# A change to a kernel

A Trainium2 kernel in raw Bass. Each change is traced through the code before it is run; then its result is given, and at the end why.

## The inputs

From the reference program:

~~~python
D_MODEL = 1024
BATCH = 1
SEQ = 512
DEPTH = 1
MEM_LEN = 256
ATTN_HEADS = 16
ATTN_KV_HEADS = 4
HEAD_DIM = 64
WINDOW = 128
BLOCK = 128
SSD_EXPAND = 2
D_INNER = SSD_EXPAND * D_MODEL
SSD_HEAD_DIM = 64
SSD_HEADS = D_INNER // SSD_HEAD_DIM
SSD_GROUPS = 8
D_STATE = 128
CONV_K = 5
CHUNK = 128
X_HEADS = 4
X_HEAD_DIM = 128
D_FF = 4 * D_MODEL
EPS = 1e-6
Q_W = ATTN_HEADS * HEAD_DIM
KV_W = ATTN_KV_HEADS * HEAD_DIM
BC_W = SSD_GROUPS * D_STATE
XBC_W = D_INNER + 2 * BC_W
DT_W = 2 * SSD_HEADS
GATE_W = 2 * D_MODEL
OFF_K = Q_W
OFF_V = OFF_K + KV_W
OFF_Z = OFF_V + KV_W
OFF_XBC = OFF_Z + D_INNER
OFF_DT = OFF_XBC + XBC_W
OFF_GATE = OFF_DT + DT_W
D_IN_PROJ = OFF_GATE + GATE_W
CHUNK_2 = 64
ROPE_THETA = 10000.0
A_HEADS = 8
A_DK = 64
A_DV = 64
CONV_K_2 = 4
B_HEADS = 8
B_KV_HEADS = 2
B_HD = 64
IDX_HEADS = 8
IDX_HD = 64
TOPK_MAX = 256
N_GROUPS = 4
EXPERTS_PER_GROUP = 4
N_EXPERTS = N_GROUPS * EXPERTS_PER_GROUP
TOPK_IN_GROUP = 2
D_EXPERT = 256
A_QK_W = A_HEADS * A_DK
def setup_inputs(seed=0):
    out = dict(first_inputs(seed))
    for name, value in second_inputs(seed + 1).items():
        if name != "x":
            out[name + "_2"] = value
    return out
def setup_inputs(seed=0):
    import zlib
    import numpy as np
    out = dict(_drawn_inputs(seed))
    spreads = {}
    factors = {'attn_sink': 7.432,
     'conv_b': 2.708,
     'd_skip': 3.666,
     'norm_cross': 5.583,
     'norm_mem': 5.48,
     'b_gate_2': 5.098,
     'a_norm_g_2': 3.445,
     'b_router_group_2': 27.217,
     'b_router_expert_2': 12.046,
     'final_norm_g_2': 8.0,
     'norm_ffn': 3.907,
     'norm2_g_2': 3.138}
    for name, (base, spread) in spreads.items():
        noise = np.random.default_rng([zlib.crc32(name.encode()), seed]).standard_normal(out[name].shape)
        drawn = base * np.exp(spread * noise) if base else spread * noise
        out[name] = jnp.asarray(drawn.astype(out[name].dtype))
    for name, factor in factors.items():
        out[name] = (out[name] * factor).astype(out[name].dtype)
    return out
~~~

## The kernel

This version passes the check below. Parts that the changes do not touch are left out, as marked.

~~~python
from contextlib import ExitStack
import numpy as np
import concourse.bass as bass
from concourse import mybir
ALU = mybir.AluOpType
ACT = mybir.ActivationFunctionType
F32 = mybir.dt.float32
I32 = mybir.dt.int32
F32R = mybir.dt.float32r
AX = mybir.AxisListType
P = 128
T = 512
NT = T // P
D = 1024
DC = D // P
BANK = 512
EPS = 1e-6
WIDE = 256
NEG = -1e30
MEM = 256
HEADS, KV_HEADS, HD = 16, 4, 64
D_INNER, SSD_HEADS, GROUPS, D_STATE, TAPS = 2048, 32, 8, 128, 5
GH = SSD_HEADS // GROUPS
GW = D_INNER // GROUPS
X_HEADS, XD = 4, 128
D_FF = 4096
OFF_K = HEADS * HD
OFF_V = OFF_K + KV_HEADS * HD
OFF_Z = OFF_V + KV_HEADS * HD
OFF_XBC = OFF_Z + D_INNER
OFF_DT = OFF_XBC + D_INNER + 2 * GROUPS * D_STATE
OFF_GATE = OFF_DT + 2 * SSD_HEADS
AH, AD, TAPS_2 = 8, 64, 4
BH, BKV = 8, 2
# ... lines 35 to 47 left out
    def __init__(self, tensor):
        self.hi, self.lo = tensor[:, 0], tensor[:, 1]
    def shaped(self, chunks, n):
        part = Pair.__new__(Pair)
        part.hi, part.lo = (t.rearrange("p a b -> p (a b)")[:, 0:chunks * n].rearrange("p (a b) -> p a b", a=chunks)
                            for t in (self.hi, self.lo))
        return part
class Core:
    def __init__(self, nc, ctx):
        self.nc, self.ctx = nc, ctx
        self.ps = ctx.enter_context(nc.psum_tensor("ps", [P, 8, BANK], F32))
        self.ring = ctx.enter_context(nc.sbuf_tensor("ring", [P, 2, 4096], F32))
# ... lines 60 to 62 left out
        self.top = 0
        self.pairs = 0
        self.landed = [self.semaphore(f"raw_weights_landed_{s}") for s in range(Project.RAW)]
        self.raw_count = [0] * Project.RAW
        self.hi_made = self.semaphore("weights_hi_made")
        self.split = self.semaphore("weights_split")
        self.pair_hi = self.semaphore("activation_hi_made")
        self.pair_made = self.semaphore("activation_split")
        self.unit_ready = self.semaphore("product_ready")
        self.unit_stored = {e: self.semaphore(f"product_stored_{e}") for e in ("act", "dve")}
        self.followed = self.semaphore("product_followed")
        self.slots = self.units = self.chunks = self.follows = 0
        self.stored = {"act": 0, "dve": 0}
        self.fence = {e: self.semaphore(f"stage_done_{e}") for e in ("pe", "act", "dve", "pool")}
    def semaphore(self, name):
        return self.ctx.enter_context(self.nc.semaphore(name))
    def take_pair(self, chunks, n):
        size = 2 * chunks * n
        self.top = -(-self.top // 8) * 8
        assert self.top + size <= self.arena_size, (self.top, size)
        t = self.nc.alloc_sbuf_tensor_at(f"pair_{self.pairs}", [P, 2, chunks, n], F32R,
                                         offset=self.arena_at + 4 * self.top)
# ... lines 85 to 90 stand in the diff
        v = self.arena[:, self.top:self.top + n]
        self.top += n
        if len(shape) == 2:
            v = v.rearrange("p (a b) -> p a b", a=shape[0])
        elif len(shape) == 3:
            v = v.rearrange("p (a b c) -> p a b c", a=shape[0], b=shape[1])
        elif len(shape) == 4:
            v = v.rearrange("p (a b c d) -> p a b c d", a=shape[0], b=shape[1], c=shape[2])
        return v
    def finish(self, eng, name):
        eng.drain().then_inc(self.fence[name], 1)
    def begin(self, eng, stage):
        if stage:
            for other in self.fence.values():
                eng.wait_ge(other, stage)
def product(nc, out, lhs, rhs, start, stop):
    nc.tensor.matmul(out, lhs[1], rhs[0], start=start, stop=False)
    nc.tensor.matmul(out, lhs[0], rhs[1], start=False, stop=False)
# ... lines 109 to 127 stand in the diff
        chunks = follows = 0
        self.slot0, self.unit0, self.stored0 = core.slots, core.units, dict(core.stored)
        if start:
            core.chunks += start[2]
        self.chunk0, self.follow0, self.landed0 = core.chunks, core.follows, list(core.raw_count)
        for j in jobs:
            for i in range(j.slots):
                first = len(self.units)
                step = dict(j=j, i=i, first=first, needs=dict(count) if j.needs and i == 0 else None,
# ... lines 137 to 145 left out
        self.count, self.chunks, self.follows = count, chunks, follows
# ... lines 147 to 152 left out
        core.chunks += repeat * chunks
        core.follows += repeat * follows
# ... lines 155 to 160 stand in the diff
        with eng.Fori(0, self.repeat) as r:
# ... lines 162 to 166 left out
    def sync(self, sp):
        core = self.core
        if self.slot0:
            sp.wait_ge(core.split, self.slot0)
        if self.repeat == 1:
# ... lines 172 to 178 stand in the diff
            self.rounds(sp, lambda r: [self.load(sp, k, r) for k in range(self.n)])
# ... lines 180 to 192 left out
    def split_hi(self, act, k, r):
        core, n = self.core, self.width(k)
        par = k % self.RAW
        act.wait_ge(core.landed[par], self.landed0[par] + 16 * (k // self.RAW + 1) + 16 // self.RAW * self.n * r)
        act.activation(self.pair.hi[:, k % 2, 0:n], self.raw(k)[:, 0:n], ACT.Copy).then_inc(core.hi_made, 1)
    def split_lo(self, dve, k, r):
        core, n = self.core, self.width(k)
# ... lines 200 to 228 left out
    def source_lo(self, dve, k, r):
        if k < self.n and self.plan[k]["source"]:
            step = self.plan[k]
# ... lines 232 to 236 left out
    def multiply(self, pe, k, r):
        core, nc = self.core, self.core.nc
        step = self.plan[k]
        j, first = step["j"], step["first"]
        pe.wait_ge(core.split, self.slot0 + k + 1 + r * self.n)
        self.wait_needs(pe, step, r)
        w = [t[:, k % 2, 0:j.kc * j.cols].rearrange("p (k n) -> p k n", k=j.kc) for t in (self.pair.hi, self.pair.lo)]
        a = (j.act.hi, j.act.lo)
        for u in range(j.per_slot):
            m = first + u
            bank = m % self.BANKS
            if m >= self.BANKS or self.repeat > 1:
# ... lines 249 to 252 left out
                pe.wait_ge(core.unit_stored[e], self.stored0[e] + c + r * self.count[e])
                if f > 0:
                    pe.wait_ge(core.followed, self.follow0 + f + r * self.follows)
                else:
                    assert not self.units[m - self.BANKS][2] or m < self.BANKS and self.repeat == 1
# ... lines 258 to 263 stand in the diff
                    mm = product(nc, core.ps[0:width, bank, 0:j.nt], [x[:, c, u * P:u * P + width] for x in w],
                                 [x[:, c, 0:j.nt] for x in a], **flags)
# ... lines 266 to 277 stand in the diff
                    e, c, _ = self.units[m - j.per_slot]
                    eng.wait_ge(core.unit_stored[e], self.stored0[e] + c + r * self.count[e])
                j.store(eng, i, u, core.ps[:, m % self.BANKS, :], r).then_inc(core.unit_stored[name], 1)
            elif j.follow:
                eng.wait_ge(core.unit_stored["act"], self.stored0["act"] + self.units[m][1] + r * self.count["act"])
                j.follow(eng, i, u, r).then_inc(core.followed, 1)
        if k + 2 < self.n or self.repeat > 1:
            if name == "act":
                eng.wait_ge(core.unit_ready, self.unit0 + first + j.per_slot + r * len(self.units))
# ... lines 287 to 289 left out
        if k + 1 < self.n and self.plan[k + 1]["source"]:
            if name == "act":
                eng.wait_ge(core.unit_ready, self.unit0 + first + j.per_slot + r * len(self.units))
# ... lines 293 to 295 left out
    def scalar(self, act):
        self.split_hi(act, 0, 0)
        assert not (self.plan[0]["source"] and self.repeat > 1)
        self.start_hi(act)
# ... lines 300 to 305 stand in the diff
        self.start_lo(dve)
# ... lines 307 to 316 stand in the diff
def columns_of(w, kc, width, base=0, row0=0):
    view = w.rearrange("(k p) n -> p k n", p=P)
    return lambda i, r: view[:, row0:row0 + kc, base + i * width:base + (i + 1) * width]
def feature_norm(core, stage, src, gain, dst, nt=T):
    nc, ps = core.nc, core.ps
    mark = core.top
    sq = core.take(DC, nt)
    v, r, a = core.take(nt), core.take(nt), core.take(nt)
    core.top = mark
    squares, summed, var_ready, root_ready = core.norm_sems
    k = core.norms
    core.norms += 1
    def scalar(act):
        for c in range(DC):
            act.activation(sq[:, c, :], src[:, c, :], ACT.Square).then_inc(squares, 1)
        act.wait_ge(var_ready, k + 1)
        act.activation(r, v, ACT.Sqrt).then_inc(root_ready, 1)
    def tensor(pe):
        for c in range(DC):
            pe.wait_ge(squares, DC * k + c + 1)
            mm = nc.tensor.matmul(ps[:, 4, 0:nt], core.ones, sq[:, c, :], start=c == 0, stop=c == DC - 1)
        mm.then_inc(summed, 1)
    def vector(dve):
        dve.wait_ge(summed, k + 1)
        dve.tensor_scalar(v, ps[:, 4, 0:nt], 1.0 / D, EPS, ALU.mult, ALU.add).then_inc(var_ready, 1)
        dve.wait_ge(root_ready, k + 1)
        newton_rsqrt(core, dve, v, r, a)
        for c in range(DC):
# ... lines 345 to 350 stand in the diff
    dve.tensor_tensor(a, r, r, ALU.mult)
    dve.drain()
    dve.tensor_tensor(a, a, v, ALU.mult)
    dve.drain()
    dve.tensor_scalar(a, a, -0.5, 1.5, ALU.mult, ALU.add)
    dve.drain()
    dve.tensor_tensor(r, r, a, ALU.mult)
    dve.drain()
def mixer_kernel(nc, IN, out, debug):
    with ExitStack() as ctx:
        core = Core(nc, ctx)
        ps = core.ps
# ... lines 363 to 368 stand in the diff
        PROWS = 3
        rows = core.take(PROWS, P)
        cols = core.take(PROWS * P)
        col = {}
        pieces, at = [], 0
        for name, n in (("norm_mix", 8), ("norm_cross", 8), ("norm_mem", 8), ("norm_ffn", 8), ("norm_final", 8),
# ... lines 375 to 381 left out
            done = 0
            while done < n:
                m = min(n - done, P - at % P)
                pieces.append((rows[at % P:at % P + m, at // P, :], flat[done:done + m, :]))
                done, at = done + m, at + m
        assert at <= PROWS * P
        x_at = core.top
        xT = core.take(DC, T)
        hT = core.take(DC, T)
# ... lines 391 to 398 left out
        def stage_load():
            mark = core.top
# ... lines 401 to 419 left out
            def vector(dve):
                dve.memset(rows, 0.0).then_inc(s_prow, 1)
                for c in range(DC // 2):
                    dve.wait_ge(s_turned, c + 1)
                    dve.tensor_copy(xT[:, c, :], ps[:, c, :]).then_inc(s_copied, 1)
                dve.wait_ge(s_turned, DC + 1)
                dve.tensor_copy(cols, ps[:, 0, 0:PROWS * P]).then_inc(s_made, 1)
            def scalar(act):
                for c in range(DC // 2, DC):
                    act.wait_ge(s_turned, c + 1)
                    act.activation(xT[:, c, :], ps[:, c, :], ACT.Copy)
            def tensor(pe):
# ... lines 432 to 437 left out
                pe.wait_ge(s_small, 16 * len(pieces))
# ... lines 439 to 443 left out
        s_turned_to = sem("activations_turned")
        turns = [0]
        def turn(src, dst, chunks, nt=T):
            base = turns[0]
            turns[0] += chunks
            def tensor(pe):
                for c in range(chunks):
                    for t in range(nt // P):
                        mm = nc.tensor.transpose(ps[:, c, t * P:(t + 1) * P], src[:, t, c * P:(c + 1) * P], core.ident)
                    mm.then_inc(s_turned_to, 1)
            def vector(dve):
                for c in range(chunks):
# ... lines 456 to 474 stand in the diff
            return lambda eng, i, u, acc, r: eng.tensor_tensor(dst[:, i * per_slot + u, :], acc,
                                                               dst[:, i * per_slot + u, :], ALU.add)
        def gate_store(dst, bias=None):
            def store(eng, i, u, acc, r):
                m = i * 2 + u
                return eng.activation(dst[:, m, :], acc, ACT.Sigmoid, bias=0.0 if bias is None else bias[:, m:m + 1])
            return store
        def times_store(dst, gate, per_slot=2):
# ... lines 483 to 486 left out
        def add_times_store(dst, gate, scratch, per_slot=2, wait=None):
            def store(eng, i, u, acc, r):
                m = i * per_slot + u
                if wait:
                    eng.wait_ge(*wait)
                eng.tensor_tensor(scratch[:, u % 2, :], acc, gate[:, m, :], ALU.mult)
                eng.drain()
                return eng.tensor_tensor(dst[:, m, :], dst[:, m, :], scratch[:, u % 2, :], ALU.add)
            return store
        def broadcast(src, n):
# ... lines 497 to 502 stand in the diff
            kd = core.take(KV_HEADS, T)
            v = core.take(NT, KV_HEADS * HD)
            W = 3 * P
            dist = core.take(W)
            dist2 = core.take(W)
            sink = core.take(HEADS)
            above = core.top
            attn = core.take(NT, D)
# ... lines 511 to 516 stand in the diff
                for half in range(2):
                    for copy in range(2):
                        ins = eng.activation(kd[64 * copy:64 * copy + 64, 2 * u + half, :],
                                             acc[64 * half:64 * half + 64, :], ACT.Copy)
                return ins
# ... lines 522 to 536 stand in the diff
             out_stored) = mix_sems
            first_sp = first["sp"]
            def sync(sp):
                sp.dma_start(sink, broadcast(IN["attn_sink"], HEADS)).then_inc(s_sink, 16)
                first_sp(sp)
            first["sp"] = sync
            def pool(gp):
# ... lines 544 to 549 left out
                gp.affine_select(out=dist2, in_=dist2, compare_op=ALU.is_ge, fill=1e32, base=2 * P,
                                 pattern=[[-1, W]], channel_multiplier=1)
# ... lines 552 to 643 stand in the diff
                dve.tensor_scalar(a, x, -1.0, None, ALU.mult)
# ... lines 645 to 666 left out
            def scalar(act):
                act.wait_ge(r0, base + 1)
                act.activation(u, u, ACT.Exp).then_inc(r1, 1)
            return vector, scalar
        ssdT = None
        def stages_ssd():
            mark = core.top
# ... lines 674 to 676 left out
            H = SSD_HEADS
# ... lines 678 to 681 left out
            whole = core.take(2, NT, H)
            bias, alog = core.take(2, H), core.take(2, H)
# ... lines 684 to 689 left out
            s_par, sp0, sp1, s_a, s_exp, s_a_ready, s_sums = (
# ... lines 691 to 701 stand in the diff
            def sync(sp):
                core.begin(sp, before)
# ... lines 704 to 711 stand in the diff
                for c in range(NT):
# ... lines 713 to 722 left out
                                                       in1=alog[:, d, :], op0=ALU.mult, op1=ALU.mult)
# ... lines 724 to 732 stand in the diff
                soft_a(act)
                act.wait_ge(s_sums, 1)
                flat = lambda t: t.rearrange("p d c h -> p (d c h)")
# ... lines 736 to 744 stand in the diff
                for bank, masks in ((0, (LE, GE)), (1, (core.ones, core.ones)), (2, (GT, LT))):
# ... lines 746 to 1119 left out
            def ssd_pool(gp):
                with gp.Fori(0, GROUPS) as g:
                    def steps(n):
# ... lines 1123 to 1145 left out
                    ins.then_inc(diag_done, 1)
# ... lines 1147 to 1175 stand in the diff
            memT = core.take(DC, MEM)
# ... lines 1177 to 1180 left out
            pr, pt = core.take(3, MEM), core.take(2, MEM)
            U = X_HEADS * NT
            shift, total, den = (core.take(U) for _ in range(3))
            above = core.top
            mt = core.take(MT, D)
            s_mem, normed = sem("memory_landed"), sem("cross_probs_normed")
            (scores_ready, scores_read, shift_ready, probs_ready, probs_turned, turned_copied, out_ready,
             out_stored) = mix_sems
            U0 = HEADS * NT
            before = len(stages)
# ... lines 1191 to 1284 left out
        ROUNDS = 4
# ... lines 1286 to 1359 left out
            def scalar(act):
                act.wait_ge(pads, 1)
                first_act(act)
            first["act"] = scalar
            first_dve = first["dve"]
            def vector(dve):
                dve.memset(up[:, :, 0:PAD], 0.0).then_inc(pads, 1)
                first_dve(dve)
# ... lines 1368 to 1877 left out
            def vector(dve):
                first_dve(dve)
                angle_vector(dve)
# ... lines 1881 to 2074 left out
        def stages_moe():
# ... lines 2076 to 2247 left out
            yield Project(core, weights, [j for e in range(PER) for j in expert(e)] +
                               [down(IN["w_exp_down_2"][0].rearrange("e f n -> (e f) n"), expT)],
                               repeat=ROUNDS, start=(hP, hT, DC)).programs()
        def stages_store():
            mark = core.top
# ... lines 2253 to 2256 left out
            def tensor(pe):
                for c in range(DC):
                    for t in range(NT):
                        mm = nc.tensor.transpose(ps[:, c, t * P:(t + 1) * P], hT[:, c, t * P:(t + 1) * P], core.ident)
                    mm.then_inc(f_turned, 1)
            def vector(dve):
                for c in range(0, DC, 2):
                    dve.wait_ge(f_turned, c + 1)
                    dve.tensor_copy(final[:, :, c * P:(c + 1) * P], ps[:, c, :].rearrange("p (t n) -> p t n", t=NT))
            def scalar(act):
                for c in range(1, DC, 2):
                    act.wait_ge(f_turned, c + 1)
                    act.activation(final[:, :, c * P:(c + 1) * P], ps[:, c, :].rearrange("p (t n) -> p t n", t=NT),
                                   ACT.Copy)
            yield dict(pe=tensor, dve=vector, act=scalar)
            before = len(stages)
# ... lines 2273 to 2277 left out
            yield dict(sp=sync)
# ... lines 2279 to 2299 stand in the diff
        for st in stages_ssd():
            run(st)
        core.top = mark2 = core.top - DC * T
# ... lines 2303 to 2312 left out
        core.top = mark2
        for st in stages_moe():
            run(st)
        core.top = mark2
# ... lines 2317 to 2359 left out
    arrays, IN = {}, {}
# ... lines 2361 to 2363 left out
        IN[name] = nc.dram_tensor(f"in_{name}", a.shape, mybir.dt.from_np(a.dtype), kind="ExternalInput").ap()
# ... lines 2365 to 2372 left out
~~~

## The check

Each version is built for the chip and then run in the instruction-level simulator with its race detector on. The run must end, and the outputs must be finite and agree with the reference within bounds. A version can fail by a data race, a semaphore race, a deadlock, NaN or inf, wrong values, a read of memory that it has not written, or a refusal by the build. The simulator fills memory that was never written with NaN and refuses most reads of bytes that still belong to an earlier tile.

## Change 1, to the kernel above

~~~diff
--- before.py
+++ after.py
@@ -85,6 +85,11 @@
         self.pairs += 1
         self.top += size
         return Pair(t)
+    def pair_at(self, at, chunks, n):
+        top, self.top = self.top, at
+        pair = self.take_pair(chunks, n)
+        self.top = top
+        return pair
     def take(self, *shape):
         n = int(np.prod(shape))
         assert self.top + n <= self.arena_size, (self.top, n)
@@ -109,19 +114,28 @@
     return nc.tensor.matmul(out, lhs[0], rhs[0], start=False, stop=stop)
 class Job:
     def __init__(self, kind, weights, act, kc, cols, slots, store, on="act", nt=T, needs=False, source=None,
-                 follow=None, with_last=False):
+                 follow=None, with_last=False, fresh=None):
         self.kind, self.weights, self.act, self.kc, self.cols = kind, weights, act, kc, cols
         self.slots, self.store, self.on, self.nt, self.needs = slots, store, on, nt, needs
-        self.source, self.follow, self.with_last = source, follow, with_last
+        self.source, self.follow, self.with_last, self.fresh = source, follow, with_last, fresh
         self.per_slot = -(-cols // P) if kind == "features" else nt // P
         assert kc * cols <= Project.SLOT
         assert not follow or on == "act"
+class Beside:
+    def __init__(self, steps, **engines):
+        self.steps, self.engines = steps, engines
+        self.done = dict.fromkeys(engines, 0)
+    def upto(self, name, eng, n):
+        while name in self.engines and self.done[name] < min(n, self.steps):
+            self.engines[name](eng, self.done[name])
+            self.done[name] += 1
 class Project:
     BANKS = 4
     SLOT = 2048
     RAW = 4
-    def __init__(self, core, weights, jobs, repeat=1, start=None, params=None):
+    def __init__(self, core, weights, jobs, repeat=1, start=None, params=None, lead=None, beside=None, between_loads=None):
         self.core, self.repeat, self.pair, self.start = core, repeat, weights, start
+        self.lead, self.beside, self.between_loads = lead or {}, beside, between_loads
         self.plan, self.units = [], []
         self.params = params
         count = {"act": 0, "dve": 0}
@@ -155,6 +169,15 @@
         for e in count:
             core.stored[e] += repeat * count[e]
         assert repeat == 1 or (self.n % self.RAW == 0 and len(self.units) % self.BANKS == 0)
+        assert not beside or repeat == 1
+        self.pieces = sum(p["j"].per_slot * p["j"].kc for p in self.plan)
+    def steps_by(self, pieces):
+        return -(-self.beside.steps * pieces // self.pieces)
+    def aside(self, name, eng, pieces):
+        if self.beside:
+            self.beside.upto(name, eng, self.steps_by(pieces))
+    def pieces_before(self, k, u):
+        return sum(p["j"].per_slot * p["j"].kc for p in self.plan[:k]) + u * self.plan[k]["j"].kc
     def rounds(self, eng, body):
         if self.repeat == 1:
             return body(0)
@@ -172,7 +195,11 @@
             for k in range(self.n):
                 if k == self.RAW and self.params:
                     self.params(sp)
+                if self.between_loads:
+                    self.between_loads(sp, k)
                 self.load(sp, k, 0)
+            if self.between_loads:
+                self.between_loads(sp, self.n)
             if self.n <= self.RAW and self.params:
                 self.params(sp)
         else:
@@ -258,6 +285,8 @@
             for c in range(j.kc):
                 if step["source"] and u == 0:
                     pe.wait_ge(core.pair_made, self.chunk0 + step["chunks"] + c + 1 + r * self.chunks)
+                if j.fresh is not None and step["i"] == 0 and u == 0:
+                    pe.wait_ge(core.pair_made, j.fresh + c + 1)
                 flags = dict(start=c == 0, stop=c == j.kc - 1)
                 if j.kind == "features":
                     width = min(P, j.cols - u * P)
@@ -266,12 +295,15 @@
                 else:
                     mm = product(nc, core.ps[:, bank, 0:j.cols], [x[:, c, u * P:(u + 1) * P] for x in a],
                                  [x[:, c, :] for x in w], **flags)
-            mm.then_inc(core.unit_ready, 1)
+                if c == j.kc - 1:
+                    mm.then_inc(core.unit_ready, 1)
+                self.aside("pe", pe, self.pieces_before(k, u) + c + 1)
     def put(self, eng, name, k, r):
         core, step = self.core, self.plan[k]
         j, i, first = step["j"], step["i"], step["first"]
         for u in range(j.per_slot):
             m = first + u
+            self.aside(name, eng, self.pieces_before(k, u + 1))
             if j.on == name:
                 eng.wait_ge(core.unit_ready, self.unit0 + m + 1 + r * len(self.units))
                 if j.with_last:
@@ -300,6 +332,8 @@
         self.source_hi(act, 0, 0)
         if self.n > 1:
             self.split_hi(act, 1, 0)
+        if "act" in self.lead:
+            self.lead["act"](act)
         self.rounds(act, lambda r: [self.put(act, "act", k, r) for k in range(self.n)])
     def vector(self, dve):
         self.split_lo(dve, 0, 0)
@@ -307,10 +341,14 @@
         self.source_lo(dve, 0, 0)
         if self.n > 1:
             self.split_lo(dve, 1, 0)
+        if "dve" in self.lead:
+            self.lead["dve"](dve)
         self.rounds(dve, lambda r: [self.put(dve, "dve", k, r) for k in range(self.n)])
     def tensor(self, pe):
         if self.start:
             pe.wait_ge(self.core.pair_made, self.chunk0)
+        if "pe" in self.lead:
+            self.lead["pe"](pe)
         self.rounds(pe, lambda r: [self.multiply(pe, k, r) for k in range(self.n)])
     def programs(self):
         return dict(sp=self.sync, pe=self.tensor, act=self.scalar, dve=self.vector)
@@ -345,6 +383,45 @@
             dve.scalar_tensor_tensor(out=dst[:, c, :], in0=src[:, c, :], scalar=gain[:, c:c + 1], in1=r,
                                      op0=ALU.mult, op1=ALU.mult)
     return dict(act=scalar, pe=tensor, dve=vector)
+def norm_pair(core, src, gain, whole, pair, may_write):
+    nc, ps, nt = core.nc, core.ps, T
+    sq = core.take(DC, nt)
+    v, r, a = core.take(nt), core.take(nt), core.take(nt)
+    squares, summed, var_ready, root_ready = core.norm_sems
+    k = core.norms
+    core.norms += 1
+    chunk0 = core.chunks
+    core.chunks += DC
+    scaled0 = core.scaled_count
+    core.scaled_count += DC
+    def scalar(act):
+        for c in range(DC):
+            act.activation(sq[:, c, :], src[:, c, :], ACT.Square).then_inc(squares, 1)
+        act.wait_ge(var_ready, k + 1)
+        act.activation(r, v, ACT.Sqrt).then_inc(root_ready, 1)
+        act.wait_ge(*may_write)
+        for c in range(DC):
+            act.wait_ge(core.scaled, scaled0 + c + 1)
+            act.activation(pair.hi[:, c, :], whole[:, c, :], ACT.Copy).then_inc(core.pair_hi, 1)
+    def tensor(pe):
+        for c in range(DC):
+            pe.wait_ge(squares, DC * k + c + 1)
+            mm = nc.tensor.matmul(ps[:, 4, 0:nt], core.ones, sq[:, c, :], start=c == 0, stop=c == DC - 1)
+        mm.then_inc(summed, 1)
+    def vector(dve):
+        dve.wait_ge(summed, k + 1)
+        dve.tensor_scalar(v, ps[:, 4, 0:nt], 1.0 / D, EPS, ALU.mult, ALU.add).then_inc(var_ready, 1)
+        dve.wait_ge(root_ready, k + 1)
+        newton_rsqrt(core, dve, v, r, a)
+        for c in range(DC + 1):
+            if c < DC:
+                dve.scalar_tensor_tensor(out=whole[:, c, :], in0=src[:, c, :], scalar=gain[:, c:c + 1], in1=r,
+                                         op0=ALU.mult, op1=ALU.mult).then_inc(core.scaled, 1)
+            if c:
+                dve.wait_ge(core.pair_hi, chunk0 + c)
+                dve.tensor_tensor(pair.lo[:, c - 1, :], whole[:, c - 1, :], pair.hi[:, c - 1, :].bitcast(F32),
+                                  ALU.subtract).then_inc(core.pair_made, 1)
+    return dict(act=scalar, pe=tensor, dve=vector), chunk0
 def newton_rsqrt(core, dve, v, r, a):
     dve.reciprocal(r, r)
     dve.drain()
@@ -363,6 +440,7 @@
         sem = core.semaphore
         core.norm_sems = [core.semaphore(n) for n in ("squares_ready", "squares_summed", "variance_ready", "root_ready")]
         core.norms = 0
+        core.scaled, core.scaled_count = core.semaphore("norm_scaled"), 0
         core.ident = core.take(P)
         core.ones = core.take(P)
         LE, GT, LT, GE = (core.take(P) for _ in range(4))
@@ -456,19 +534,21 @@
                     dve.wait_ge(s_turned_to, base + c + 1)
                     dve.tensor_copy(dst[:, c, :], ps[:, c, 0:nt])
             return dict(pe=tensor, dve=vector)
-        def project(jobs, params=None):
+        def project(jobs, params=None, lead=None, beside=None, between_loads=None):
             mark = core.top
-            n = max(j.source.shape[1] * j.source.shape[2] for j in jobs)
-            act, weights = core.take_pair(1, n), core.take_pair(2, Project.SLOT)
+            n = max([j.source.shape[1] * j.source.shape[2] for j in jobs if j.source is not None] or [0])
+            act, weights = n and core.take_pair(1, n), core.take_pair(2, Project.SLOT)
             core.top = mark
             last = None
             for j in jobs:
+                if j.act:
+                    continue
                 same = j.source is last
                 last = j.source
                 j.act = act.shaped(j.kc, j.nt)
                 if same:
                     j.source = None
-            return Project(core, weights, jobs, params=params).programs()
+            return Project(core, weights, jobs, params=params, lead=lead, beside=beside, between_loads=between_loads).programs()
         def copy_store(dst, scale=1.0, per_slot=2):
             return lambda eng, i, u, acc, r: eng.activation(dst[:, i * per_slot + u, :], acc, ACT.Copy, scale=scale)
         def add_store(dst, per_slot=2):
@@ -497,6 +577,10 @@
             return bass.AP(src.tensor, src.offset, [[0, P], [1, n]])
         mix_sems = [sem(f"attention_{n}") for n in ("scores_ready", "scores_read", "shift_ready", "probs_ready",
                                                     "probs_turned", "turned_copied", "mix_ready", "mix_stored")]
+        x_parked = nc.dram_tensor("x_parked", (P, DC, T), F32, kind="Internal").ap()
+        gate_parked = nc.dram_tensor("gate_parked", (P, DC, T), F32, kind="Internal").ap()
+        s_x_parked, s_gate_parked = sem("x_stream_parked"), sem("gate_parked")
+        hP1 = core.pair_at(x_at, DC, T)
         def stage_attention():
             mark = core.top
             qT = core.take(DC, T)
@@ -511,6 +595,9 @@
             s, pr, pt = core.take(3, W), core.take(3, W), core.take(2, W)
             U = HEADS * NT
             top, shift, total, esink, den = (core.take(U) for _ in range(5))
+            gate = core.take(DC, T)
+            staged = core.take(2, T)
+            beside_at = core.top
             core.top = above
             w = IN["w_in"][0]
             def k_store(eng, i, u, acc, r):
@@ -522,15 +609,18 @@
             def dt_store(eng, i, u, acc, r):
                 n = 2 * SSD_HEADS
                 return eng.activation(dt_raw[:, u * n:(u + 1) * n], acc[:, 0:n], ACT.Copy)
-            jobs = [Job("features", columns_of(w, DC, 256), None, DC, 256, 4, copy_store(qT, HD ** -0.5),
-                             source=hT),
-                    Job("features", columns_of(w, DC, 256, OFF_K), None, DC, 256, 1, k_store, source=hT),
-                    Job("tokens", columns_of(w, DC, 256, OFF_V), None, DC, 256, 1,
-                             lambda eng, i, u, acc, r: eng.activation(v[:, u, :], acc[:, 0:256], ACT.Copy),
-                             source=hT),
-                    Job("tokens", columns_of(w, DC, WIDE, OFF_DT), None, DC, WIDE, 1, dt_store,
-                        source=hT)]
-            first = project(jobs)
+            lead, fresh = norm_pair(core, xT, col["norm_mix"], hT, hP1, (s_x_parked, 16))
+            jobs = [Job("features", columns_of(w, DC, 256), hP1, DC, 256, 4, copy_store(qT, HD ** -0.5),
+                        fresh=fresh),
+                    Job("features", columns_of(w, DC, 256, OFF_K), hP1, DC, 256, 1, k_store),
+                    Job("tokens", columns_of(w, DC, 256, OFF_V), hP1, DC, 256, 1,
+                             lambda eng, i, u, acc, r: eng.activation(v[:, u, :], acc[:, 0:256], ACT.Copy)),
+                    Job("tokens", columns_of(w, DC, WIDE, OFF_DT), hP1, DC, WIDE, 1, dt_store)]
+            before = len(stages)
+            def park_x(sp):
+                core.begin(sp, before)
+                sp.dma_start(x_parked, xT).then_inc(s_x_parked, 16)
+            first = project(jobs, params=park_x, lead=lead)
             core.top = mark
             s_sink, s_dist, sum_ready = sem("sink_landed"), sem("distances_made"), sem("sums_ready")
             (scores_ready, scores_read, shift_ready, probs_ready, probs_turned, turned_copied, out_ready,
@@ -552,92 +642,108 @@
                 gp.drain().then_inc(s_dist, 1)
             first["pool"] = pool
             units = [(h, b, max(0, b - 1), min(NT, b + 2)) for h in range(HEADS) for b in range(NT)]
-            def tensor(pe):
-                for u in range(U + 3):
-                    if u < U:
-                        h, b, k0, k1 = units[u]
-                        r = 64 * (h % 2)
-                        if u >= 3:
-                            pe.wait_ge(scores_read, u - 2)
-                        nc.tensor.matmul(ps[:, u % 3, 0:(k1 - k0) * P], qT[r:r + 64, h // 2, b * P:(b + 1) * P],
-                                         kd[r:r + 64, h // 4, k0 * P:k1 * P], start=True, stop=True)\
-                            .then_inc(scores_ready, 1)
-                    if 2 <= u <= U + 1:
-                        n = u - 2
-                        h, b, k0, k1 = units[n]
-                        pe.wait_ge(probs_ready, n + 1)
-                        if n >= 2:
-                            pe.wait_ge(turned_copied, n - 1)
-                        for k in range(k1 - k0):
-                            mm = nc.tensor.transpose(ps[:, 3 + n % 2, k * P:(k + 1) * P],
-                                                     pr[:, n % 3, k * P:(k + 1) * P], core.ident)
-                        mm.then_inc(probs_turned, 1)
+            def tensor(pe, u):
+                if u < U:
+                    h, b, k0, k1 = units[u]
+                    r = 64 * (h % 2)
+                    if u >= 2:
+                        pe.wait_ge(scores_read, u - 1)
+                    nc.tensor.matmul(ps[:, 4 + u % 2, 0:(k1 - k0) * P], qT[r:r + 64, h // 2, b * P:(b + 1) * P],
+                                     kd[r:r + 64, h // 4, k0 * P:k1 * P], start=True, stop=True)\
+                        .then_inc(scores_ready, 1)
+                if 2 <= u <= U + 1:
+                    n = u - 2
+                    h, b, k0, k1 = units[n]
+                    pe.wait_ge(probs_ready, n + 1)
+                    if n >= 1:
+                        pe.wait_ge(turned_copied, n)
+                    for k in range(k1 - k0):
+                        mm = nc.tensor.transpose(ps[:, 6, k * P:(k + 1) * P], pr[:, n % 3, k * P:(k + 1) * P],
+                                                 core.ident)
+                    mm.then_inc(probs_turned, 1)
+                if u >= 3:
+                    n = u - 3
+                    h, b, k0, k1 = units[n]
+                    pe.wait_ge(turned_copied, n + 1)
+                    if n >= 1:
+                        pe.wait_ge(out_stored, n)
+                    for k in range(k1 - k0):
+                        mm = nc.tensor.matmul(ps[:, 7, n % 2 * HD:(n % 2 + 1) * HD], pt[:, n % 2, k * P:(k + 1) * P],
+                                              v[:, k0 + k, (h // 4) * HD:(h // 4 + 1) * HD],
+                                              start=k == 0, stop=k == k1 - k0 - 1)
+                    mm.then_inc(out_ready, 1)
+            def vector(dve, u):
+                if u == 0:
+                    dve.wait_ge(s_dist, 1)
+                    dve.tensor_tensor(dist, dist, dist2, ALU.max)
+                    dve.drain()
+                    dve.wait_ge(s_sink, 16)
+                if u < U:
+                    h, b, k0, k1 = units[u]
+                    n = (k1 - k0) * P
+                    w0 = (k0 - b + 1) * P
+                    dve.wait_ge(scores_ready, u + 1)
                     if u >= 3:
-                        n = u - 3
-                        h, b, k0, k1 = units[n]
-                        pe.wait_ge(turned_copied, n + 1)
-                        if n >= 2:
-                            pe.wait_ge(out_stored, n - 1)
-                        for k in range(k1 - k0):
-                            mm = nc.tensor.matmul(ps[:, 5 + n % 2, 0:HD], pt[:, n % 2, k * P:(k + 1) * P],
-                                                  v[:, k0 + k, (h // 4) * HD:(h // 4 + 1) * HD],
-                                                  start=k == 0, stop=k == k1 - k0 - 1)
-                        mm.then_inc(out_ready, 1)
-            def vector(dve):
-                dve.wait_ge(s_dist, 1)
-                dve.tensor_tensor(dist, dist, dist2, ALU.max)
-                dve.drain()
-                dve.wait_ge(s_sink, 16)
-                for u in range(U + 3):
-                    if u < U:
-                        h, b, k0, k1 = units[u]
-                        n = (k1 - k0) * P
-                        w0 = (k0 - b + 1) * P
-                        dve.wait_ge(scores_ready, u + 1)
-                        if u >= 3:
-                            dve.wait_ge(probs_ready, u - 2)
-                        dve.scalar_tensor_tensor(out=s[:, u % 3, 0:n], in0=dist[:, w0:w0 + n],
-                                                 scalar=-(2.0 ** (-8.0 * (h + 1) / HEADS)),
-                                                 in1=ps[:, u % 3, 0:n], op0=ALU.mult, op1=ALU.add)\
-                            .then_inc(scores_read, 1)
-                        dve.drain()
-                        dve.tensor_reduce(top[:, u:u + 1], s[:, u % 3, 0:n], AX.X, ALU.max)
-                        dve.drain()
-                        dve.tensor_scalar(shift[:, u:u + 1], top[:, u:u + 1], sink[:, h:h + 1], -1.0,
-                                          ALU.max, ALU.mult).then_inc(shift_ready, 1)
+                        dve.wait_ge(probs_ready, u - 2)
+                    dve.scalar_tensor_tensor(out=s[:, u % 3, 0:n], in0=dist[:, w0:w0 + n],
+                                             scalar=-(2.0 ** (-8.0 * (h + 1) / HEADS)),
+                                             in1=ps[:, 4 + u % 2, 0:n], op0=ALU.mult, op1=ALU.add)\
+                        .then_inc(scores_read, 1)
+                    dve.drain()
+                    dve.tensor_reduce(top[:, u:u + 1], s[:, u % 3, 0:n], AX.X, ALU.max)
+                    dve.drain()
+                    dve.tensor_scalar(shift[:, u:u + 1], top[:, u:u + 1], sink[:, h:h + 1], -1.0,
+                                      ALU.max, ALU.mult).then_inc(shift_ready, 1)
+                if u >= 3:
+                    n = u - 3
+                    h, b = units[n][:2]
+                    dve.wait_ge(sum_ready, n + 1)
+                    dve.tensor_tensor(den[:, n:n + 1], total[:, n:n + 1], esink[:, n:n + 1], ALU.add)
+                    dve.drain()
+                    dve.reciprocal(den[:, n:n + 1], den[:, n:n + 1])
+                    dve.drain()
+                    dve.wait_ge(out_ready, n + 1)
+                    dve.tensor_scalar(attn[:, b, h * HD:(h + 1) * HD], ps[:, 7, n % 2 * HD:(n % 2 + 1) * HD],
+                                      den[:, n:n + 1], None, ALU.mult).then_inc(out_stored, 1)
+            def scalar(act, u):
+                if u == 0:
+                    act.wait_ge(s_sink, 16)
+                if u < U:
+                    h, b, k0, k1 = units[u]
+                    n = (k1 - k0) * P
+                    act.wait_ge(shift_ready, u + 1)
                     if u >= 3:
-                        n = u - 3
-                        h, b = units[n][:2]
-                        dve.wait_ge(sum_ready, n + 1)
-                        dve.tensor_tensor(den[:, n:n + 1], total[:, n:n + 1], esink[:, n:n + 1], ALU.add)
-                        dve.drain()
-                        dve.reciprocal(den[:, n:n + 1], den[:, n:n + 1])
-                        dve.drain()
-                        dve.wait_ge(out_ready, n + 1)
-                        dve.tensor_scalar(attn[:, b, h * HD:(h + 1) * HD], ps[:, 5 + n % 2, 0:HD],
-                                          den[:, n:n + 1], None, ALU.mult).then_inc(out_stored, 1)
-            def scalar(act):
-                act.wait_ge(s_sink, 16)
-                for u in range(U + 2):
-                    if u < U:
-                        h, b, k0, k1 = units[u]
-                        n = (k1 - k0) * P
-                        act.wait_ge(shift_ready, u + 1)
-                        if u >= 3:
-                            act.wait_ge(probs_turned, u - 2)
-                        act.activation(pr[:, u % 3, 0:n], s[:, u % 3, 0:n], ACT.Exp, bias=shift[:, u:u + 1],
-                                       accum_out=total[:, u:u + 1]).then_inc(probs_ready, 1)
-                        act.activation(esink[:, u:u + 1], sink[:, h:h + 1], ACT.Exp, bias=shift[:, u:u + 1])\
-                            .then_inc(sum_ready, 1)
-                    if u >= 2:
-                        n = u - 2
-                        h, b, k0, k1 = units[n]
-                        act.wait_ge(probs_turned, n + 1)
-                        if n >= 2:
-                            act.wait_ge(out_ready, n - 1)
-                        act.activation(pt[:, n % 2, 0:(k1 - k0) * P], ps[:, 3 + n % 2, 0:(k1 - k0) * P], ACT.Copy)\
-                            .then_inc(turned_copied, 1)
-            return first, dict(pe=tensor, dve=vector, act=scalar), attn
+                        act.wait_ge(probs_turned, u - 2)
+                    act.activation(pr[:, u % 3, 0:n], s[:, u % 3, 0:n], ACT.Exp, bias=shift[:, u:u + 1],
+                                   accum_out=total[:, u:u + 1]).then_inc(probs_ready, 1)
+                    act.activation(esink[:, u:u + 1], sink[:, h:h + 1], ACT.Exp, bias=shift[:, u:u + 1])\
+                        .then_inc(sum_ready, 1)
+                if 2 <= u <= U + 1:
+                    n = u - 2
+                    h, b, k0, k1 = units[n]
+                    act.wait_ge(probs_turned, n + 1)
+                    if n >= 2:
+                        act.wait_ge(out_ready, n - 1)
+                    act.activation(pt[:, n % 2, 0:(k1 - k0) * P], ps[:, 6, 0:(k1 - k0) * P], ACT.Copy)\
+                        .then_inc(turned_copied, 1)
+            def park_store(eng, i, u, acc, r):
+                m = 2 * i + u
+                if m >= 2:
+                    eng.wait_ge(s_gate_parked, 16 * (m - 1))
+                return eng.activation(staged[:, m % 2, :], acc, ACT.Sigmoid)
+            act0 = core.stored["act"]
+            def store_gates(sp, k):
+                for m in ((2 * k - 12, 2 * k - 11) if k < 8 else range(4, 8)):
+                    if m >= 0:
+                        sp.wait_ge(core.unit_stored["act"], act0 + m + 1)
+                        sp.dma_start(gate_parked[:, m, :], staged[:, m % 2, :]).then_inc(s_gate_parked, 16)
+            core.top = beside_at
+            gates = project([
+                Job("features", columns_of(w, DC, 256, OFF_GATE + D), hP1, DC, 256, 4, park_store),
+                Job("features", columns_of(w, DC, 256, OFF_GATE), hP1, DC, 256, 4, gate_store(gate))],
+                beside=Beside(U + 3, pe=tensor, dve=vector, act=scalar), between_loads=store_gates)
+            core.top = mark
+            return first, gates, attn, gate
         def softplus(x, u, a, b, ready, base, act_too):
             r0, r1 = ready
             def vector(dve):
@@ -691,11 +797,10 @@
                 sem(n) for n in ("ssd_parameters_landed", "softplus_arg", "softplus_exp", "a_log_exp", "decay_exp",
                                  "log_decays_ready", "decay_sums_ready"))
             before = len(stages)
-            parked = nc.dram_tensor("parked", (2, P, DC, T), F32, kind="Internal").ap()
-            s_parked, s_unparked, s_h_hi = sem("streams_parked"), sem("streams_back"), sem("ssd_input_hi_made")
+            parked = nc.dram_tensor("parked", (P, DC, T), F32, kind="Internal").ap()
+            s_parked, s_unparked = sem("streams_parked"), sem("streams_back")
             here = core.top
-            core.top = x_at
-            hP = core.take_pair(DC, T)
+            hP = hP1
             core.top = merged_at
             wP = core.take_pair(2, DC * P)
             core.top = here
@@ -704,8 +809,7 @@
                 sp.dma_start(bias.rearrange("p d h -> p (d h)"), broadcast(IN["dt_bias"], 2 * H)).then_inc(s_par, 16)
                 sp.dma_start(alog.rearrange("p d h -> p (d h)"), broadcast(IN["a_log"], 2 * H)).then_inc(s_par, 16)
                 sp.dma_start(dskip, broadcast(IN["d_skip"], H)).then_inc(s_par, 16)
-                sp.dma_start(parked[0], xT).then_inc(s_parked, 16)
-                sp.dma_start(parked[1], merged).then_inc(s_parked, 16)
+                sp.dma_start(parked, merged).then_inc(s_parked, 16)
             soft_v, soft_a = softplus(raw, u_, a_, b_, (sp0, sp1), 0, None)
             def decay_vector(dve):
                 dve.wait_ge(s_par, 48)
@@ -724,9 +828,6 @@
                 ins.then_inc(s_a_ready, 1)
                 dve.wait_ge(s_exp, 1)
                 dve.tensor_tensor(wst, wst, dt, ALU.mult)
-                for c in range(DC):
-                    dve.wait_ge(s_h_hi, c + 1)
-                    dve.tensor_tensor(hP.lo[:, c, :], hT[:, c, :], hP.hi[:, c, :].bitcast(F32), ALU.subtract)
             def decay_scalar(act):
                 act.wait_ge(s_par, 48)
                 act.activation(alog, alog, ACT.Exp).then_inc(s_a, 1)
@@ -736,9 +837,7 @@
                 act.activation(flat(into), ps[:, 0, 0:2 * NT * H], ACT.Exp)
                 act.activation(flat(whole), ps[:, 1, 0:2 * NT * H], ACT.Exp)
                 act.activation(flat(wst), ps[:, 2, 0:2 * NT * H], ACT.Exp).then_inc(s_exp, 1)
-                act.wait_ge(s_parked, 32)
-                for c in range(DC):
-                    act.activation(hP.hi[:, c, :], hT[:, c, :], ACT.Copy).then_inc(s_h_hi, 1)
+                act.wait_ge(s_parked, 16)
             def decay_tensor(pe):
                 pe.wait_ge(s_a_ready, 1)
                 n = NT * H
@@ -1147,29 +1246,25 @@
                     for n in range(4, 8):
                         steps(n)
             ssd = dict(sp=ssd_sync, pe=ssd_tensor, act=ssd_scalar, dve=ssd_vector, pool=ssd_pool)
-            def whole_again(dve):
-                for c in range(DC):
-                    dve.tensor_tensor(hT[:, c, :], hP.hi[:, c, :].bitcast(F32), hP.lo[:, c, :].bitcast(F32), ALU.add)
             def unpark(sp):
-                core.begin(sp, before + 3)
-                sp.dma_start(merged, parked[1]).then_inc(s_unparked, 16)
-                sp.dma_start(xT, parked[0]).then_inc(s_unparked, 16)
+                core.begin(sp, before + 2)
+                sp.dma_start(gate, gate_parked).then_inc(s_unparked, 16)
+                sp.dma_start(merged, parked).then_inc(s_unparked, 16)
+                sp.dma_start(xT, x_parked).then_inc(s_unparked, 16)
             gate = core.arena[:, inner:inner + DC * T].rearrange("p (a b) -> p a b", a=DC)
             core.top = inner + DC * T
             scratch = core.take(2, T)
             w_branch = IN["w_ssd_branch"][0]
             join = project(
-                [Job("features", columns_of(w, DC, 256, OFF_GATE + D), None, DC, 256, 4, gate_store(gate),
-                          source=hT)] +
                 [Job("features", columns_of(w_branch, DC, 256, row0=c), None, DC, 256, 4,
-                     add_times_store(merged, gate, scratch, wait=(s_unparked, 32)), on="dve",
+                     add_times_store(merged, gate, scratch, wait=(s_unparked, 48)), on="dve",
                      source=ssdT[:, c:c + DC, :])
                  for c in (0, DC)] +
                 [Job("features", columns_of(IN["w_out"][0], DC, 256), None, DC, 256, 4, add_store(xT),
                           on="dve", source=merged, needs=True)],
                 params=unpark)
             core.top = mark
-            return dict(sp=sync, pe=decay_tensor, act=decay_scalar, dve=decay_vector), ssd, dict(dve=whole_again), join
+            return dict(sp=sync, pe=decay_tensor, act=decay_scalar, dve=decay_vector), ssd, join
         def stages_cross():
             mark = core.top
             MT = MEM // P
@@ -2279,21 +2374,16 @@
         stages = []
         run = stages.append
         run(stage_load())
-        run(feature_norm(core, 1, xT, col["norm_mix"], hT))
         dt_raw = core.take(NT * 2 * SSD_HEADS)
         merged_at = core.top
         merged = core.take(DC, T)
         mark2 = core.top
-        proj_qkv, attention, attn = stage_attention()
+        proj_qkv, attention, attn, gate = stage_attention()
         run(proj_qkv)
         run(attention)
-        mark = core.top
         attnT = core.take(DC, T)
-        gate = core.take(DC, T)
         run(turn(attn, attnT, DC))
-        w1 = IN["w_in"][0]
         run(project([
-            Job("features", columns_of(w1, DC, 256, OFF_GATE), None, DC, 256, 4, gate_store(gate), source=hT),
             Job("features", columns_of(IN["w_attn_branch"][0], DC, 256), None, DC, 256, 4,
                      times_store(merged, gate), on="dve", source=attnT)]))
         core.top = mark2
~~~

### Trace

1. The hunks in order.
- `pair_at`: builds a pair at a given arena offset and restores `top`.
- `Job.fresh`, `Beside`, `Project(lead, beside, between_loads)`: chunk waits on `pair_made`, steps interleaved in `multiply` and `put`, and SP calls between loads.
- `norm_pair`: norm and split in one; bank 4, `norm_sems`, `core.scaled`, `pair_hi`, `pair_made`.
- `project`: `n` may be 0; jobs that already have an `act` are skipped.
- `x_parked`, `gate_parked`, and `hP1` at `x_at`.
- `stage_attention`: adds `gate`, `staged`, `beside_at`; the attention runs on banks 4 to 7 beside the gate products on banks 0 to 3; `park_store` and `store_gates` use `s_gate_parked`.
- SSD: `hP = hP1`, one parked stream, three unparks, `whole_again` removed.
- Driver: `gate` comes from `stage_attention`; its own `take(DC, T)` is gone; the project keeps only the branch job.

2. Does `hP1` over `xT` and `hT` destroy live data? `pair.hi` covers `xT` and `pair.lo` covers `hT`. ACT writes `hi[c]` only after `act.wait_ge(*may_write)`, which is the park DMA at 16, and after `core.scaled` reaches `scaled0 + c + 1`, which follows DVE's read of `src[:, c]`. DVE then forms `lo[c-1]` in place from `whole[c-1]` after `pair_hi`. For c = 0, a middle c = 4 and c = 7 the counts are 1, 5 and 8. The DMA has one producer for its 16. These orders are complete.

3. Can the first project hang on `park_x`? It has 4+1+1+1 = 7 slots, so `k == self.RAW` calls it before load 4. `core.begin(sp, 1)` needs only the load stage. ACT reaches the lead after splits 0 and 1, and loads 0 to 3 are already issued by then. PE waits `j.fresh + c + 1` per chunk. No cycle shows.

4. Is `n and core.take_pair(1, n)` sound with n = 0? It gives `act = 0`, and every job there holds `hP1`, so `act.shaped` is never called.

5. Attention steps, banks first. At u = 2 PE writes bank 4 after `scores_read >= 1`; at u = 3 bank 5 after 2. Bank 6 for n = 1 waits `turned_copied >= 1`. Bank 7 for n = 1 waits `out_stored >= 1`, so PE does not write while DVE reads the other half, which the Trainium skill's PSUM page would count as a collision. Projection units stay on banks 0 to 3. PSUM is clean.

6. Can the interleave deadlock? Pieces are 8 slots × 2 × 8 = 128 and steps are 67. ACT before storing unit 0 runs up to ceil(67·8/128) = 5 steps; PE issues the same 5 after its 8th piece. PE step u needs ACT step u-1 at most (`turned_copied >= u-2`) and DVE step u-1 (`out_stored >= u-3`). ACT step u needs DVE step u (`shift_ready`) and PE step u (`probs_turned`). DVE step u needs ACT step u-1 (`sum_ready`) and PE step u (`out_ready`). At u = 66 only the last unit's tail remains. Every edge points to an equal or earlier step with no loop inside one step.

7. `store_gates`, by hand. Eight slots: k = 0 to 5 give negative m; k = 6 gives m = 0, 1; k = 7 gives 2, 3; the final call with k = 8 gives 4 to 7. SP waits `unit_stored["act"] >= act0 + m + 1`, then issues the DMA with `.then_inc(s_gate_parked, 16)`. Load 6 comes after DMA 0 and 1 and needs split 2, made at the end of slot 0. It does not block.

8. Does `eng.wait_ge(s_gate_parked, 16 * (m - 1))` prove that DMA m-2 has read `staged[:, m % 2]`?
- m = 0 and m = 1: no wait. ACT writes halves 0 and 1, and `unit_stored` reaches act0+1, then act0+2.
- SP issues DMA 0 at act0+1 and DMA 1 at act0+2. It never waits for DMA 0 to complete.
- m = 2: ACT waits for 16, meant as DMA 0. DMA 1 may already be in flight, since its only condition was ACT's own store of m = 1. Increments of DMA 1 can supply part or all of the 16.
- m = 3 waits for 32, and DMA 2 may be issued once m = 2 is stored, with DMA 1 still open. The same holds up to m = 7 at 96, with DMA 6 possibly open.

The DMA page of the Trainium skill says completion is not FIFO per issuing engine and that two DMAs in flight on one semaphore let a wait pass early. So the wait at 16 can be met by different increments, and `staged` half 0 can be overwritten while DMA 0 still reads. The weight loads use one `landed` semaphore per raw slot; this one is shared by both halves. It is a fault in the wait itself.

9. Remaining place: is the returned `gate` still reserved when it is read? Offsets from `mark2`, in floats: `qT` to 4096, `kd` to 6144, `v` to 7168, `dist` and `dist2` to 7936, `sink` to 7952, `attn` to 12048, `s`, `pr`, `pt` (1152+1152+768) to 15120, five of 64 to 15440. `gate` is 15440 to 19536. The function ends with `core.top = mark`, so `attnT` takes 0 to 4096. The branch project takes `take_pair(1, 4096)`, 4096 to 12288, then `take_pair(2, 2048)`, 12288 to 20480. The weight pair covers all of `gate`.

10. What follows from it? The pair's hi slot 1 is 14336 to 16384 and its lo half 16384 to 20480. `split_hi(act, 1, 0)` and both `split_lo` calls overwrite gate chunks before `times_store` reads the first one. The bytes that `times_store` then reads hold weight parts and no gate values, on every schedule. Moreover ACT's split of slot 3 follows only `unit_ready` for slot 1 in the printed lines, while DVE may still be reading gate chunks 0 and 1; lines 287 to 289 are left out, so that order is open.

11. SSD and unpark: `unpark` begins at `before + 2`, matching the removed stage, and the store waits for 48, the total of three DMAs. `act.wait_ge(s_parked, 16)` matches one DMA. `gate_parked` was filled a few stages earlier, and the only waits on it are those of step 8 (up to 96 of 128). Space: about 14080 + 28752 floats, some 167 KiB plus a 32 KiB ring; `arena_size` is left out.

12. Weighing. Two faults stand. The `s_gate_parked` ambiguity is met first, in the attention stage, and is present in the ordering whatever the timing. The overwritten `gate` comes two stages later and would fail the check too, if the run got there. The forecast is that the check stops at the semaphore race; the doubt is whether the detector orders same-queue DMA completions, in which case the gate overlap still fails it.

Verdict before the run: it fails with a semaphore race (chance of passing: 4 in 100).

### Result

The version failed with a semaphore race.

~~~text
SemaphoreRace: Activation (I-14504) waits for semaphore $138 gate_parked >= 16, which can be met by SP (I-127) (incremented it to 16) and also by SP (I-129) (incremented it to 32): on hardware the wait may pass after either.
~~~

## Trying a fix

Step 8 found it: `gate_parked >= 16` can be met by SP's I-127 or I-129, likely DMAs 0 and 1. Each half of `staged` needs its own semaphore. DMAs 6 and 7 are never waited for, so ACT must do that too; step 9's `gate` overlap needs reserved space.

~~~diff
--- before.py
+++ after.py
@@ -580,9 +580,10 @@
         x_parked = nc.dram_tensor("x_parked", (P, DC, T), F32, kind="Internal").ap()
         gate_parked = nc.dram_tensor("gate_parked", (P, DC, T), F32, kind="Internal").ap()
-        s_x_parked, s_gate_parked = sem("x_stream_parked"), sem("gate_parked")
+        s_x_parked, s_gate_parked = sem("x_stream_parked"), [sem(f"gate_parked_{s}") for s in range(2)]
         hP1 = core.pair_at(x_at, DC, T)
         def stage_attention():
             mark = core.top
             qT = core.take(DC, T)
+            gate = core.take(DC, T)
             kd = core.take(KV_HEADS, T)
             v = core.take(NT, KV_HEADS * HD)
@@ -596,5 +597,4 @@
             U = HEADS * NT
             top, shift, total, esink, den = (core.take(U) for _ in range(5))
-            gate = core.take(DC, T)
             staged = core.take(2, T)
             beside_at = core.top
@@ -730,5 +730,5 @@
                 m = 2 * i + u
                 if m >= 2:
-                    eng.wait_ge(s_gate_parked, 16 * (m - 1))
+                    eng.wait_ge(s_gate_parked[m % 2], 16 * (m // 2))
                 return eng.activation(staged[:, m % 2, :], acc, ACT.Sigmoid)
             act0 = core.stored["act"]
@@ -737,5 +737,5 @@
                     if m >= 0:
                         sp.wait_ge(core.unit_stored["act"], act0 + m + 1)
-                        sp.dma_start(gate_parked[:, m, :], staged[:, m % 2, :]).then_inc(s_gate_parked, 16)
+                        sp.dma_start(gate_parked[:, m, :], staged[:, m % 2, :]).then_inc(s_gate_parked[m % 2], 16)
             core.top = beside_at
             gates = project([
@@ -743,4 +743,10 @@
                 Job("features", columns_of(w, DC, 256, OFF_GATE), hP1, DC, 256, 4, gate_store(gate))],
                 beside=Beside(U + 3, pe=tensor, dve=vector, act=scalar), between_loads=store_gates)
+            gates_act = gates["act"]
+            def gates_scalar(act):
+                gates_act(act)
+                for parked_half in s_gate_parked:
+                    act.wait_ge(parked_half, 64)
+            gates["act"] = gates_scalar
             core.top = mark
             return first, gates, attn, gate
@@ -2383,4 +2389,5 @@
         run(attention)
         attnT = core.take(DC, T)
+        core.take(DC, T)
         run(turn(attn, attnT, DC))
         run(project([
~~~

DMA m is issued only after ACT's wait for DMA m-2, so each half's count has one meaning. Both halves end at 64 before ACT finishes the stage. `gate` now lies at 4096 to 8192 from `mark2`, and the driver's reservation puts the branch pairs at 8192 to 24576, below the attention peak of 28752. The risk is a hidden fault in left-out lines, such as early writes into the shifted space; passing is more likely than not. Chance of passing: 80 in 100.

The patched version passed the check.

The pass confirms the patch as a whole; the version was not run on a chip. It cures the fault. The `gate` move was not tested alone. "Each half of `staged` needs its own semaphore" is too narrow: one semaphore would also do if SP waited for each parking DMA's full count before it issued the next. "ACT must do that too" is too narrow as well: any engine with a fence could wait. In the patch that wait is ordered before the branch project, whose weight pair, 16384 to 24576, covers `staged` at 19536 to 20560. What is given up is any overlap of the last parking DMAs with the next stage.

## Why change 1 failed

The deciding rule stands in the DMA page of the Trainium skill: completion is not FIFO per issuing engine, and two DMAs in flight on one semaphore can let a wait pass early. A chip can be harmed, because ACT may overwrite half 0 while DMA 0 still reads it (not run). Before the change the gates stayed in SBUF, so no DMA drained them.

The last two DMAs need to be ordered before later uses: their source bytes and their result in `gate_parked` are both used later, and SP has no stage fence of its own. ACT's waits for 64 on each half, four DMAs of 16, come before ACT's fence and so supply it.

The trace in hindsight. The forecast was right. Step 8 decided it. The result settles the doubt in step 12 about whether same-queue completions count as ordered: for the increments of two DMAs in flight on one semaphore they do not.

The offsets in step 9 recount correctly: `gate` at 15440 to 19536, under a weight pair at 12288 to 20480. No run shows that fault. The patched version lacks it, since `gate` lies at 4096 to 8192 and the driver reserves that space.

Step 11 counted waits up to 96 of 128 but did not follow them: the failing `unpark` reads `gate_parked` with no wait on `s_gate_parked` for the last DMAs, and the branch project's weight pair covers most of `staged`. The patched version waits for both halves.

Step 10 left one order open on left-out lines. Step 6 misnames one edge: at DVE step u the wait is `sum_ready` >= u - 2, which ACT meets in its step u - 3, not u - 1. The edge still points to an earlier step, so the finding of no deadlock there stands.

To carry over. When a staging buffer of two halves is drained by DMAs, check for every wait that guards reuse of a half whether the next half's DMA can already be in flight on the same semaphore. Then check that whatever reads the drained data back, or reuses the staging space, comes after a wait for the full total or another wait that proves those DMAs complete.
